# A change to a kernel

A Trainium2 kernel in Tile. Each change is traced through the code before it is run; then its result is given, and at the end why.

## The inputs

From the reference program:

~~~python
D_MODEL = 1024
BATCH = 1
SEQ = 256
DEPTH = 2
GRID_W = 64
CTX_LEN = 256
N_MIXERS = 2
CHUNK = 64
EPS = 1e-6
N_ADA = 6
M_HEADS = 4
M_DV = D_MODEL // M_HEADS
M_DK = M_DV // 2
M_CONV = 3
M_QK = M_HEADS * M_DK
M_V = M_HEADS * M_DV
M_PROJ = 2 * M_QK + 2 * M_V + 4 * M_HEADS
H_HEADS = 8
H_DK = 128
H_DV = D_MODEL // H_HEADS
H_K = H_HEADS * H_DK
H_V = H_HEADS * H_DV
H_PROJ = 3 * H_K + 2 * H_V
N_EXPERTS = 16
N_GROUPS = 4
E_PER_GROUP = N_EXPERTS // N_GROUPS
TOP_K = 2
D_EXPERT = 512
N_MLSTM = (DEPTH + 1) // 2
N_HGRN = DEPTH // 2
kernel_name = 'hybrid_mlstm_hgrn2_moe_dit'
_drawn_inputs = setup_inputs
def setup_inputs(seed: int = 0) -> dict:
    key = jax.random.key(seed)
    ks = iter(jax.random.split(key, 32))
    f32 = jnp.float32
    def w(shape, fan_in, scale=1.0):
        return (scale * fan_in ** -0.5) * jax.random.normal(next(ks), shape, f32)
    def gain(shape):
        return 1.0 + 0.05 * jax.random.normal(next(ks), shape, f32)
    def small(shape, s=0.02):
        return s * jax.random.normal(next(ks), shape, f32)
    forget_base = jnp.linspace(3.0, 6.0, M_HEADS, dtype=f32)
    zeros_h = jnp.zeros((M_HEADS,), f32)
    gate_base = jnp.concatenate([zeros_h, forget_base, zeros_h, forget_base])
    return {
        'x': jax.random.normal(next(ks), (BATCH, SEQ, D_MODEL), f32),
        'c': jax.random.normal(next(ks), (BATCH, D_MODEL), f32),
        'ctx': jax.random.normal(next(ks), (BATCH, CTX_LEN, D_MODEL), f32),
        'c_ctx': jax.random.normal(next(ks), (D_MODEL,), f32),
        'ada_w': w((DEPTH, D_MODEL, N_ADA * D_MODEL), D_MODEL, 0.5),
        'ada_b': small((DEPTH, N_ADA * D_MODEL)),
        'norm_mix_g': gain((DEPTH, D_MODEL)),
        'norm_ffn_g': gain((DEPTH, D_MODEL)),
        'final_g': gain((D_MODEL,)),
        'm_w_in': w((N_MLSTM, D_MODEL, M_PROJ), D_MODEL),
        'm_conv_w': w((N_MLSTM, M_CONV, 2 * M_QK), M_CONV),
        'm_conv_b': small((N_MLSTM, 2 * M_QK)),
        'm_gate_b': gate_base + small((N_MLSTM, 4 * M_HEADS), 0.1),
        'm_head_g': gain((N_MLSTM, M_V)),
        'm_w_out': w((N_MLSTM, M_V, D_MODEL), M_V),
        'h_w_in': w((N_HGRN, D_MODEL, H_PROJ), D_MODEL),
        'h_lower_bounds': small((DEPTH, 2 * H_K), 0.1),
        'h_head_g': gain((N_HGRN, H_V)),
        'h_w_out': w((N_HGRN, H_V, D_MODEL), H_V),
        'router_w': w((D_MODEL, N_EXPERTS), D_MODEL),
        'router_bias': small((N_EXPERTS,), 0.01),
        'e_w_gate': w((DEPTH, N_EXPERTS, D_MODEL, D_EXPERT), D_MODEL),
        'e_w_up': w((DEPTH, N_EXPERTS, D_MODEL, D_EXPERT), D_MODEL),
        'e_w_down': w((DEPTH, N_EXPERTS, D_EXPERT, D_MODEL), D_EXPERT),
    }
def setup_inputs(seed=0):
    import zlib
    import numpy as np
    out = dict(_drawn_inputs(seed))
    spreads = {}
    factors = {'m_conv_b': 8.0, 'm_head_g': 3.044, 'h_lower_bounds': 8.0, 'h_head_g': 2.81}
    for name, (base, spread) in spreads.items():
        noise = np.random.default_rng([zlib.crc32(name.encode()), seed]).standard_normal(out[name].shape)
        drawn = base * np.exp(spread * noise) if base else spread * noise
        out[name] = __import__('jax').numpy.asarray(drawn.astype(out[name].dtype))
    for name, factor in factors.items():
        out[name] = (out[name] * factor).astype(out[name].dtype)
    return out
~~~

## The kernel

This version passes the check below. Parts that the changes do not touch are left out, as marked.

~~~python
import math
from contextlib import ExitStack
import concourse.bass as bass
import concourse.tile as tile
from concourse import mybir
from concourse.masks import make_identity
import concourse._compat as _compat
def _warn_once_fixed(msg, *args, **kwargs):
    kwargs.pop("level", None)
_compat.warn_once_per_call_stack = _warn_once_fixed
_compat.log.warn_once_per_call_stack = _warn_once_fixed
FT = mybir.dt.float32
FR = mybir.dt.float32r
I32 = mybir.dt.int32
U32 = mybir.dt.uint32
AF = mybir.ActivationFunctionType
OP = mybir.AluOpType
AX = mybir.AxisListType
ET = mybir.EngineType
PSUM = bass.MemoryType.PSUM
DRAM = bass.MemoryType.DRAM
D = 1024
KT = 8
# ... lines 24 to 30 stand in the diff
    def __init__(self, tc, st):
        self.tc, self.nc = tc, tc.nc
        nc = self.nc
        self.const = st.enter_context(tc.tile_pool(name="const", bufs=1))
        self.wp = st.enter_context(tc.tile_pool(name="wp", bufs=NW))
        self.res = st.enter_context(tc.tile_pool(name="res", bufs=1))
        self.wk = st.enter_context(tc.tile_pool(name="wk", bufs=2))
        self.ps = st.enter_context(tc.tile_pool(name="ps", bufs=2, space=PSUM))
        self.dr = st.enter_context(tc.tile_pool(name="dr", bufs=1, space=DRAM))
        self.wx = {}
        self.plan, self.loaded, self.free = [], 0, 0
        self.queue, self.limit, self.later = [], None, []
        self.units, self.ready, self.la = [], [], 1
    def constants(self):
# ... lines 45 to 50 left out
        nc.gpsimd.affine_select(out=self.upper, in_=self.ones, pattern=[[1, 128]], compare_op=OP.is_gt,
                                fill=0.0, base=0, channel_multiplier=-1)
    def psum(self, tag, shape=(128, 512)):
        return self.ps.tile(list(shape), FT, name=tag, tag=tag, bufs={"mm": 4, "s": 2, "bc": 2}[tag])
    def add(self, key, src, shape, pool="p"):
        self.plan.append((key, src, shape, pool))
    def pump(self):
        while self.loaded < (len(self.plan) if self.limit is None else self.limit):
            key, src, shape, pool = self.plan[self.loaded]
            if pool != "p" and pool not in self.wx:
                return
            if sum(1 for e in self.plan[self.free:self.loaded] if e[3] == pool) >= SLOTS[pool]:
                return
            t = self.slot(pool)
            v = t[:, 0:shape[0] * shape[1]].rearrange("p (k n) -> p k n", k=shape[0])
# ... lines 66 to 73 left out
    def slot(self, pool):
        return (self.wp if pool == "p" else self.wx[pool]).tile([128, 4096], FT, name="w", tag="w")
    def take(self, key):
        self.pump()
        i = [q[0] for q in self.queue].index(key)
        return self.queue.pop(i)[1]
    def done(self, n=1):
        self.free += n
        self.pump()
# ... lines 83 to 94 left out
    def prep_unit(self, pool=False):
        key, fn, last = self.units.pop(0)
# ... lines 97 to 121 left out
        for _ in range(n):
# ... lines 123 to 129 left out
    def vector_loads(self, c, c_ctx, norm_mix_g, norm_ffn_g, conv_w, conv_b, m_head_g, h_head_g, lower):
# ... lines 131 to 136 left out
        for a, src in (("c", c_ctx[None, :]), (1, c), ("nm", norm_mix_g), ("nf", norm_ffn_g), ("cw", conv_w),
# ... lines 138 to 142 left out
            R, o, eng = (self.R[0], o, nc.sync) if o < 4 else (self.R[1], o - 4, nc.gpsimd)
# ... lines 144 to 168 left out
    def ada0_bias(self):
        nc = self.nc
        ab = self.ab0 = self.wk.tile([128, 512], FT, name="ab", tag="ab", bufs=2)
# ... lines 172 to 175 left out
    def ada0(self, norm):
        nc, ab = self.nc, self.ab0
# ... lines 178 to 198 left out
    def ada_bias(self, l, g):
        nc = self.nc
        ab = self.wk.tile([128, 512], FT, name="ab", tag="ab", bufs=2)
# ... lines 202 to 206 left out
    def ada(self, l, g, ahead=None):
        nc = self.nc
        ab = self.bias.pop(0)
# ... lines 210 to 245 left out
    def row(self, l, i, vec, t, eng=None):
        (eng or self.nc.gpsimd).dma_start(t, self.MD[l][i, vec * D:(vec + 1) * D].partition_broadcast(128))
        return t
    def rstd(self, xs, n, outs=None):
        return self.rsqrt(self.sumsq(xs, outs or [self.junk(n)] * len(xs)), 1.0 / n, len(xs))
# ... lines 251 to 257 left out
        return self.wk.tile([128, 256], mybir.dt.bfloat16, name="junk", tag="junk", bufs=1)[:, 0:n]
# ... lines 259 to 268 left out
    def normT(self, l, S, cols=False, dg=None):
# ... lines 270 to 273 left out
        fs = [t[:, i // 2, (i % 2) * 512:(i % 2 + 1) * 512].rearrange("p (a b) -> p a b", a=2) for i in range(4)]
        self.hT = hi, lo
        early = dg is None
        if early:
            dg = t[:, 3, 0:512].rearrange("p (a b) -> p a b", a=4)
# ... lines 279 to 310 left out
        last = None
        for c, g in enumerate(todo):
# ... lines 313 to 316 left out
            last = new
            if early and g[0] == 1 or g is todo[-1]:
                second(*last)
                last = None
# ... lines 321 to 366 left out
    def gates(self, p):
# ... lines 368 to 370 left out
        z, e, zero, RT, F = [gt[:, 512 * i:512 * i + 512] for i in range(5)]
        F = F[0:36]
# ... lines 373 to 425 left out
        for _ in self.tok_proj(hT, range(4), ps):
# ... lines 427 to 443 left out
    def m_core(self, h, q, k, V, H):
        nc, mp = self.nc, self.mp
        nm, Wt, pos = [], [], ({}, {})
# ... lines 447 to 455 left out
        for s in range(4):
            if s % 2 == 0:
                yield
            S = self.psum("s", [128, 512])
            nc.tensor.matmul(S, k[:, s * 128:(s + 1) * 128], q, start=True, stop=True)
            for d in range(2):
                W = Wt[d]
# ... lines 463 to 498 left out
        for _ in self.tok_proj(hT, js, ps):
# ... lines 500 to 616 left out
        sx, tx = [self.wk.tile([128, 512], I32, name=n, tag="t2")[:, 0:128] for n in ("sx", "tx")]
        nc.gpsimd.iota(sx, pattern=[[0, 128]], base=0, channel_multiplier=1)
        nc.gpsimd.iota(tx, pattern=[[1, 128]], base=0, channel_multiplier=0)
# ... lines 620 to 630 left out
    def h_proj(self, h, hT, out):
        nc, hq = self.nc, self.hq
        v = nc.vector
        X = hq.tile([128, 2, 512], FT, name="X", tag="X", bufs=2)
        T = hq.tile([128, 3, 256], FT, name="T", bufs=2)
# ... lines 636 to 638 left out
        for a in range(3):
# ... lines 640 to 661 left out
            P = f[:, 256:512]
# ... lines 663 to 671 left out
    def h_core(self, h, pr, I, O):
        nc, hq = self.nc, self.hq
        v = nc.vector
        X, T, Kc, q = pr
        hs = slice(h * 128, (h + 1) * 128)
# ... lines 677 to 679 left out
        def prep(a):
            hh = 1 << a
            nb = 256 // hh
            T = tl[-1]
# ... lines 684 to 723 left out
        p0 = level(0)
# ... lines 725 to 738 left out
        T = tl[-1]
# ... lines 740 to 762 left out
    def moe_consts(self, router_w, router_bias):
# ... lines 764 to 771 left out
        nc.gpsimd.iota(ei, pattern=[[1, NE]], base=0, channel_multiplier=0)
        nc.gpsimd.iota(si, pattern=[[0, 2], [1, 64]], base=0, channel_multiplier=0)
        nc.gpsimd.iota(ci, pattern=[[64, 128]], base=0, channel_multiplier=0)
        nc.gpsimd.iota(bi, pattern=[[64, 8], [0, NE]], base=0, channel_multiplier=0)
# ... lines 776 to 778 left out
        nc.vector.tensor_scalar(self.e512, ei[0:1, None, :].to_broadcast([1, 4, NE]), 512.0, None, op0=OP.mult)
        self.iotaS = c.tile([128, 128], FT, name="iotaS")
        nc.vector.tensor_copy(self.iotaS, si)
# ... lines 782 to 792 left out
    def router_consts(self, l):
# ... lines 794 to 797 left out
        p = self.psum("s", [128, 2, 32])
        for i in range(2):
            nc.vector.tensor_tensor(rwG[:, i], self.rw, G[:, i][:, :, None].to_broadcast([128, KT, 32]), op=OP.mult)
            for k in range(KT):
                nc.tensor.matmul(p[:, i], self.modc[l][:, 3, i, k:k + 1].to_broadcast([128, 128]), self.rw[:, k],
                                 start=k == 0, stop=k == KT - 1)
        nc.vector.tensor_copy(cst, p[:, :, 0:NE])
    def route(self, l, S, side, rows):
        nc, wk, mo, v = self.nc, self.h2p, self.mo, self.nc.vector
        J = len(S)
        T = self.T = J * 128
        pi = wk.tile([128, 2, J], I32, name="pi", bufs=1)
        pb = wk.tile([128, 2, J], FT, name="pb", bufs=1)
        nc.gpsimd.iota(pi, pattern=[[T, 2], [128, J]], base=-4096, channel_multiplier=1)
        nc.gpsimd.tensor_copy(pb, pi)
        lg = wk.tile([128, 128], FT, name="lg", bufs=1)
        nc.scalar.activation(lg[:32 * J], self.lgT[:32 * J], AF.Copy)
        ss = wk.tile([128, J], FT, name="ss", bufs=1)
        v.tensor_reduce(ss, self.ssq, axis=AX.X, op=OP.add)
        r = self.rsqrt(ss, 1.0 / D, J)
        nc.scalar.preload_act_table(AF.Sigmoid)
        p = self.psum("s", [128, 128])
        nc.tensor.transpose(p[:, :32 * J], lg[:32 * J], self.ident[:32 * J, :32 * J])
        s = wk.tile([128, J, NE], FT, name="val", bufs=1)
        for j in range(J):
# ... lines 823 to 829 stand in the diff
                nc.scalar.activation(hs[j], hs[j], AF.Copy, scale=r[:, j:j + 1])
# ... lines 831 to 837 stand in the diff
        bc = lambda a: a[:, None, :].to_broadcast([128, J, NE])
        sel = wk.tile([128, J, NE], FT, name="sel", bufs=1)
        v.tensor_tensor(sel, s, bc(self.rb), op=OP.add)
        q = sel.rearrange("p j (g a b) -> p (j g) a b", g=4, a=2)
        hi = wk.tile([128, J * 4, 2], FT, name="rhi", bufs=1)
# ... lines 843 to 852 left out
        def first_max(x, n, oh, rank):
            m = wk.tile([128, J], FT, name="fm", bufs=2)
            e = wk.tile([128, J, n], FT, name=f"fe{n}", bufs=2)
            mb = lambda: m[:, :, None].to_broadcast([128, J, n])
            v.tensor_reduce(m, x, axis=AX.X, op=OP.max)
            v.tensor_tensor(e, x, mb(), op=OP.is_ge)
            v.tensor_tensor(e, e, rank[:, None, :].to_broadcast([128, J, n]), op=OP.mult)
# ... lines 860 to 864 left out
        gb = lambda a: a[:, :, :, None].to_broadcast([128, J, 4, 4])
# ... lines 866 to 874 left out
        p = self.psum("s", [128, 128])
        pp = p[:, :J * NE]
        nc.tensor.matmul(pp, self.upper, M.rearrange("p j e -> p (j e)"), start=True, stop=False)
        for j in range(J - 1):
            nc.tensor.matmul(p[:, (j + 1) * NE:J * NE].rearrange("p (j e) -> p j e", e=NE), self.ones,
                             M[:, j][:, None, :].to_broadcast([128, J - 1 - j, NE]), start=False, stop=False)
# ... lines 881 to 884 left out
        v.tensor_tensor(x, oh, s[:, None].to_broadcast([128, 2, J, NE]), op=OP.mult)
# ... lines 886 to 888 left out
        v.tensor_tensor(w, w, d[:, None, :].to_broadcast([128, 2, J]), op=OP.mult)
        modulated(J - 1)
        x = wk.tile([128, 2, J, NE], FT, name="rx", bufs=2)
        v.tensor_tensor(x, oh, pp.rearrange("p (j e) -> p j e", e=NE)[:, None].to_broadcast([128, 2, J, NE]), op=OP.mult)
        qi = wk.tile([128, 2, J], I32, name="qi", bufs=1)
# ... lines 894 to 919 stand in the diff
        A = hp.tile([128, 2, J, 128], FT, name="A")
        B = hp.tile([128, 2, J, 128], FT, name="B")
        kj = [(k, j) for k in range(2) for j in range(J)]
        p2 = self.psum("s", [128, 3, 128])
        for k, j in kj:
            v.tensor_scalar(A[:, k, j], self.iotaS, sf[:, k, j:j + 1], None, op0=OP.is_equal)
            v.tensor_scalar(B[:, k, j], self.iotaC, cf[:, k, j:j + 1], pb[:, k, j:j + 1], op0=OP.is_equal, op1=OP.mult)
# ... lines 927 to 929 left out
        ix = mo.tile([128, 2, NE * 8], I32, name="slotix", bufs=1)
        f0 = hp.tile([128, 128], FT, name="f0")
        f1 = hp.tile([128, 128], FT, name="f1")
        v.tensor_scalar(f0, p2[:, 0], float(T - 4096), -2.0 * T, op0=OP.is_ge, op1=OP.mult)
# ... lines 934 to 937 left out
        NB = T // 64
        fl = wk.tile([1, NB, NE], FT, name="flf", bufs=1)
        self.fl = mo.tile([1, NB, NE], I32, name="fl", bufs=1)
        self.lv = mo.tile([1, NE], I32, name="lv", bufs=1)
        self.anym = mo.tile([1, 1], I32, name="anym", bufs=1)
        v.tensor_tensor(fl, p[0:1, None, 64:64 + NE].to_broadcast([1, NB, NE]), self.blk[:, :NB], op=OP.is_gt)
        v.tensor_tensor(self.lv, fl[:, 1], fl[:, 2], op=OP.add)
        with nc.allow_low_precision(reason="zero or one"):
            v.tensor_reduce(self.anym, fl[:, self.NP], axis=AX.X, op=OP.max)
        v.tensor_copy(self.fl, fl)
        fh = wk.tile([1, NB, NE], FT, name="fhf", bufs=1)
        self.fh = mo.tile([1, NB, NE], I32, name="fh", bufs=1)
        v.tensor_scalar(fh, self.blk[:, :NB], 32.0, None, op0=OP.add)
        v.tensor_tensor(self.fh, p[0:1, None, 64:64 + NE].to_broadcast([1, NB, NE]), fh, op=OP.is_gt)
        self.late = mo.tile([1, 1], I32, name="late", bufs=1)
        v.tensor_tensor(self.late, self.fl[:, 1, NE - 1:], self.anym, op=OP.max)
        self.tk = mo.tile([128, NE * 8], FT, name="tk", bufs=1)
# ... lines 955 to 965 stand in the diff
                    v.tensor_scalar(B[:, k, j], self.iotaC, cf[:, k, j:j + 1], w[:, k, j:j + 1], op0=OP.is_equal,
                                    op1=OP.mult)
        yield
        for i in sorted(set(side)):
            sj = [(k, j) for k, j in kj if side[j] == i]
            for k, j in sj:
                nc.tensor.matmul(p2[:, 1 + i], A[:, k, j], B[:, k, j], start=(k, j) == sj[0], stop=(k, j) == sj[-1])
# ... lines 973 to 988 stand in the diff
        return self.yt[b][e % len(self.yt[b])]
    def gather(self, e, b, x=None):
        nc = self.nc
        a = e * 8 + b
        nc.gpsimd.indirect_dma_start(
            out=self.xtile(e, b) if x is None else x, out_offset=None,
            in_=self.H2.rearrange("t (h c) -> (t h) c", h=2),
            in_offset=bass.IndirectOffsetOnAxis(ap=self.ix[:, 0, a:a + 1], axis=0),
            bounds_check=2 * self.T - 1, oob_is_err=False)
    def scatter(self, e, b):
        c = e * 8 + b
        self.nc.gpsimd.memset(self.spacer, 0.0)
        i = self.nc.gpsimd.indirect_dma_start(
            out=self.F[self.l].rearrange("t (h c) -> (t h) c", h=2),
            out_offset=bass.IndirectOffsetOnAxis(ap=self.ix[:, 1, c:c + 1], axis=0),
            in_=self.ytile(e, b), in_offset=None,
            bounds_check=4 * self.T - 1, oob_is_err=False)
# ... lines 1006 to 1011 stand in the diff
        for q in range(4):
            nc.tensor.transpose(p[:, q * 128:(q + 1) * 128], x[:, q * 128:(q + 1) * 128], self.ident)
        xT = (self.ml if b else self.mo).tile([128, 4, 128], FT, name=f"xT{b}", bufs=1 if b else 2)
        nc.scalar.activation(xT.rearrange("p a b -> p (a b)"), p, AF.Copy)
        return xT
    def gate_up(self, W, xT, arm=0, few=False, mid=None):
        nc = self.nc
        p = self.psum("s" if arm else "mm")
        g = 32 if few else 64
        n = 8 * g
        for k in range(KT):
            if mid and k == KT // 2:
                next(mid)
            x = xT[:, k % 4, (k // 4) * 64:(k // 4) * 64 + g]
            for i in range(0, 128, g):
                nc.tensor.matmul(p[i:i + g, 0:n], x, W[i // 64][:, k, i * 8 % 512:i * 8 % 512 + n],
                                 start=k == 0, stop=k == KT - 1)
        a = (self.ml if arm else self.mo).tile([64, 512], FT, name=f"sg{arm}", bufs=1)[:, 0:n]
# ... lines 1030 to 1032 left out
    def downT(self, a, arm=0):
        nc = self.nc
        pt = self.psum("s" if arm else "bc")
        n = a.shape[1] // 128
        for f in range(n):
            nc.tensor.transpose(pt[:, f * 64:(f + 1) * 64], a[:, f * 128:(f + 1) * 128], self.ident[:64, :64])
        aT = (self.ml.tile([128, 256], FT, name=f"aT{arm}") if arm else
              self.wk.tile([128, 512], FT, name="aT", tag="t2"))[:, 0:64 * n].rearrange("p (a b) -> p a b", a=n)
        nc.scalar.activation(aT, pt[:, 0:64 * n].rearrange("p (a b) -> p a b", a=n), AF.Copy)
        return aT
    def downM(self, W, aT, arm=False):
        p = self.psum("s" if arm else "mm")
        few = aT.shape[1] == 2
        g = 32 if few else 64
        n = 8 * g
        for f in range(4):
            x = aT[:, f % 2, f // 2 * 32:f // 2 * 32 + 32] if few else aT[:, f]
            for i in range(128 // g):
                self.nc.tensor.matmul(p[g * i:g * i + g, 0:n], x, W[2][:, f, i * n:(i + 1) * n],
                                      start=f == 0, stop=f == 3)
        return p
    def weigh(self, p, e, b, y=None, few=False):
        v = self.nc.vector
        c = e * 8 + b
        y = self.ytile(e, b) if y is None else y
        part = [(slice(64 * h, 64 * h + 32), slice(256 * q, 256 * q + 256), slice(64 * h + 32 * q, 64 * h + 32 * q + 32))
                for h in range(2) for q in range(2)] if few else [(slice(0, 128), slice(0, 512), slice(0, 128))]
        z = self.wk.tile([128, 512], FT, name="ze", tag="t3") if 0 in self.g2 else None
        for r, x, o in part:
            q = p[o, 0:x.stop - x.start]
            v.scalar_tensor_tensor(y[r, x], q, self.sw[r, 1, c:c + 1], self.g2[1][r, x], op0=OP.mult, op1=OP.mult)
            if 0 in self.g2:
                v.scalar_tensor_tensor(z[r, x], q, self.sw[r, 0, c:c + 1], self.g2[0][r, x], op0=OP.mult, op1=OP.mult)
        if 0 in self.g2:
            for h in range(0, 128, 64) if few else (0,):
                r = slice(h, h + 32) if few else slice(0, 128)
                v.tensor_tensor(y[r], y[r], z[r], op=OP.add)
    def arms(self, f, n, engines):
        nc = self.nc
        eng = dict(g=(ET.Pool, nc.gpsimd), p=(ET.PE, nc.tensor), a=(ET.Activation, nc.scalar), v=(ET.DVE, nc.vector))
        return self.tc.Switch({eng[x][0]: eng[x][1].value_load(f, min_val=0, max_val=n - 1) for x in engines}, n)
    def moves(self, move, e, engines="g"):
        for arm in self.arms(self.lv[:, e:e + 1], 3, engines):
            for b in range(1, 1 + arm):
# ... lines 1077 to 1083 stand in the diff
        nc = self.nc
        y = self.ytile(e, b) if y is None else y
        P = self.choice(e, b) if P is None else P
        for j, s in enumerate(self.S):
            if before:
                before(j)
            for h in range(2):
                p = self.psum("s" if b else "mm")
                o = slice(64 * h, 64 * h + 64)
                nc.tensor.matmul(p, P[o, j * 128:(j + 1) * 128], y[o], start=True, stop=True)
                x = s[:, h * 512:(h + 1) * 512]
                nc.vector.tensor_tensor(x, x, p, op=OP.add)
            if after:
                after(j)
    def more(self, W, e, b):
        if b >= self.T // 64:
            return
        for arm in self.arms(self.fl[:, b, e:e + 1], 2, "gpav"):
            if arm == 1:
                if W is None:
# ... lines 1104 to 1156 stand in the diff
                self.done(3)
    def moe_chunks(self, l, wg, wu, wd):
        r = lambda w: w.rearrange("(k p) f -> p k f", p=128)
        for i in range(3 * NE):
# ... lines 1161 to 1172 stand in the diff
        o = self.F[l].rearrange("(p r) (h c) -> p (r h) c", p=128, c=512)
        self.nc.scalar.dma_start(o, z[:, None, :].to_broadcast(list(o.shape)))
# ... lines 1175 to 1184 stand in the diff
                for i in sorted(set(side)):
                    rows[3, i] = self.row(l, i, 3, self.h2p.tile([128, D], FT, name=f"r3{i}"), nc.sync)
                    t = self.g2[i] = self.mo.tile([128, 512], FT, name=f"g2{i}", bufs=1)
# ... lines 1188 to 1236 stand in the diff
            if next(o, others) is others:
# ... lines 1238 to 1255 stand in the diff
            if a == 1:
                n.m_chunk(m_w_in[0], 0)
        for h in range(5):
            for a in range(4):
                if h < 4 and a == (1, 2, 2, 2)[h]:
                    if h < 3:
                        n.m_chunk(m_w_in[0], h + 1)
                    else:
                        n.col_chunk(("mo", 0), m_w_in[0], 2048)
                n.ada_chunk(*ada[h], a, ada_w)
        n.col_chunk(("mo", 1), m_w_in[0], 2560)
        for h in range(2):
            n.col_chunk(("mw", h), m_w_out[0], h * 512)
        n.moe_chunks(0, e_w_gate, e_w_up, e_w_down)
# ... lines 1270 to 1277 left out
        n.moe_chunks(1, e_w_gate, e_w_up, e_w_down)
        SS = [n.res.tile([128, 2, D], FT, name=f"S{i}") for i in range(2)]
        S = [SS[j // 2][:, j % 2] for j in range(4)]
        rr = ExitStack()
        with ExitStack() as ph:
            n.sp = [ph.enter_context(pool("sp", 3))]
            n.la = 2
            n.hp = ph.enter_context(pool("hp", 1))
            mp = ExitStack()
            n.mp = mp.enter_context(pool("mp", 1))
# ... lines 1288 to 1290 left out
            load = lambda j: nc.sync.dma_start(S[j], (ctx, x)[j // 2][0, (j % 2) * 128:(j % 2 + 1) * 128])
# ... lines 1292 to 1297 left out
            next(vl)
            n.limit = 1
# ... lines 1300 to 1351 left out
            for _ in range(2):
                n.prep_unit(True)
            gt = n.gates(ps[0])
            next(gt)
# ... lines 1356 to 1358 left out
            for h in range(4):
# ... lines 1360 to 1365 left out
                for cr in tail + cores:
                    for _ in cr:
                        pass
                if h == 0:
                    H = n.hp.tile([128, 4, D], FT, name="H", tag="H")
                cores = [n.m_core(h, *o, H)]
            tail = [n.ada(*ada[4])]
            for u in range(4):
                g = n.gate(H, hT, range(4), 4, u)
                for _ in range(2):
                    next(g)
                    for cr in tail + cores:
                        next(cr, None)
                if u == 1:
                    for cr in tail + cores:
                        for _ in cr:
                            pass
                if u == 3:
                    next(g)
# ... lines 1385 to 1387 left out
                    next(ro)
                for _ in g:
                    pass
            mp.close()
            n.zero_rows(0)
            n.G1[1] = n.scaled(1, 1, n.ROWS["nm"] + 1)
            rp = rr.enter_context(pool("rr0", 1, "right"))
            rt = ExitStack()
            n.rt = rt.enter_context(pool("rt0", 1, "right"))
            n.hs = [rp.tile([128, D], FT, name=f"hs{j}") for j in range(4)]
            n.rows = {(4, i): n.row(0, i, 4, n.rt.tile([128, D], FT, name=f"r4{i}")) for i in range(2)}
            g = n.hp.tile([128, 4, D], FT, name="g1", tag="H")
# ... lines 1400 to 1412 stand in the diff
            n.la = 1
            n.hp = ph.enter_context(pool("hp1", 1))
            hq = ExitStack()
            n.hq = hq.enter_context(pool("hq", 1))
            for h in range(2):
# ... lines 1418 to 1424 left out
            for i, _ in enumerate(n.normT(1, S, True, dg=dg)):
# ... lines 1426 to 1428 left out
            I = n.hp.tile([128, 4, D], FT, name="I", tag="H")
            H = SS[0]
            for u in range(4):
                ps = []
                for _ in n.tok_proj(hT, range(4), ps):
                    pass
                for i, p in enumerate(ps):
                    nc.scalar.activation(I[:, 2 * i:2 * i + 2, u * 256:(u + 1) * 256],
                                         p.rearrange("p (j n) -> p j n", j=2), AF.Copy)
                if u == 0:
                    n.hgrn_consts()
            cores = []
            for h in range(8):
# ... lines 1442 to 1448 stand in the diff
                for cr in cores:
                    next(cr, None)
            n.la = 2
            while len(n.ready) < 2:
                n.prep_unit()
# ... lines 1454 to 1456 left out
            next(ro)
            for _ in gs:
                pass
            hq.close()
            n.alt = True
            n.sp = [hq.enter_context(pool("sp2", 1))] + n.sp * 2
            rp = rr.enter_context(pool("rr1", 1, "right"))
            rt = ExitStack()
            n.rt = rt.enter_context(pool("rt1", 1, "right"))
            n.hs = [rp.tile([128, D], FT, name=f"hs{j}") for j in range(2)]
            n.rows = {(4, 1): n.row(1, 1, 4, n.rt.tile([128, D], FT, name="r41"))}
            g1 = n.row(1, 1, 2, n.rt.tile([128, D], FT, name="g1"))
# ... lines 1469 to 1487 stand in the diff
def kernel(**inputs):
    import numpy as _np
    import concourse.bacc as _bacc
    from concourse.bass_utils import run_bass_kernel_spmd as _run
    nc = _bacc.Bacc("TRN2", target_bir_lowering=False, num_devices=1)
    arrays, args = {}, []
    for name in _INS:
        a = _np.ascontiguousarray(inputs[name])
        arrays[f"in_{name}_dram"] = a
        args.append(nc.dram_tensor(f"in_{name}_dram", a.shape, mybir.dt.from_np(a.dtype), kind="ExternalInput").ap())
# ... lines 1498 to 1502 left out
~~~

## The check

Each version is built for the chip and then run in the instruction-level simulator with its race detector on. The run must end, and the outputs must be finite and agree with the reference within bounds. A version can fail by a data race, a semaphore race, a deadlock, NaN or inf, wrong values, a read of memory that it has not written, or a refusal by the build. The simulator fills memory that was never written with NaN and refuses most reads of bytes that still belong to an earlier tile. Tile gives a tile its slot at its first write; tiles of one tag take their slots in the order in which the code first writes them, while other ready work may be reordered; a deadlock over slots is found when the kernel is built.

## Change 1, to the kernel above

~~~diff
--- before.py
+++ after.py
@@ -24,7 +24,7 @@
 NE = 16
 EPS = 1e-6
 NW = 4
-SLOTS = dict(p=NW, x=2, y=1)
+SLOTS = dict(p=NW, x=2, y=1, z=2)
 def view(t, off, dims):
     return bass.AP(tensor=t.tensor, offset=t.offset + off, ap=[list(t.ap[0])] + dims)
 class Net:
@@ -823,7 +823,8 @@
             v.scalar_tensor_tensor(s[:, j], p[:, 32 * j:32 * j + NE], r[:, j:j + 1], self.cst[l][:, side[j]],
                                    op0=OP.mult, op1=OP.add)
         nc.scalar.activation(s, s, AF.Sigmoid)
-        self.H2 = self.dr.tile([T, D], FT, name=f"H2_{l}")
+        if not self.chip:
+            self.H2 = self.dr.tile([T, D], FT, name=f"H2_{l}")
         hs = self.hs
         def modulated(j):
             if j < J - 1:
@@ -831,7 +832,8 @@
                 nc.gpsimd.tensor_tensor(hs[j], hs[j], rows[3, side[j]], op=OP.add)
             else:
                 v.scalar_tensor_tensor(hs[j], hs[j], r[:, j:j + 1], rows[3, side[j]], op0=OP.mult, op1=OP.add)
-            nc.sync.dma_start(self.H2[j * 128:(j + 1) * 128], hs[j])
+            if not self.chip:
+                nc.sync.dma_start(self.H2[j * 128:(j + 1) * 128], hs[j])
         for j in range(J - 1):
             modulated(j)
         self.warm(7 + J // 2)
@@ -894,26 +896,15 @@
         qs = wk.tile([128, 2, J], I32, name="qs", bufs=1)
         with nc.allow_low_precision(reason="whole numbers below 2^13"):
             v.tensor_reduce(qi, x, axis=AX.X, op=OP.add)
+        self.pos = mo.tile([128, 2, J], FT, name="pos", bufs=1)
+        v.tensor_copy(self.pos, qi)
+        x0 = self.pickM(0, 0, self.pickP(0, 0))
         v.tensor_scalar(qs, qi, 63, None, op0=OP.bitwise_and)
         sf = wk.tile([128, 2, J], FT, name="qsf", bufs=1)
         cf = wk.tile([128, 2, J], FT, name="qcf", bufs=1)
         v.tensor_copy(sf, qs)
         v.scalar_tensor_tensor(cf, qs, -1.0, qi, op0=OP.mult, op1=OP.add)
         hp = self.h2p
-        t = wk.tile([128, 2, J], FT, name="p0t", bufs=1)
-        v.tensor_scalar(t, cf, 0.0, 1024.0, op0=OP.is_gt, op1=OP.mult)
-        v.tensor_tensor(t, t, sf, op=OP.add)
-        P = hp.tile([128, J, 64], FT, name="P0")
-        p0 = self.psum("bc")
-        for j in range(J):
-            v.tensor_scalar(P[:, j], self.iotaS[:, 0:64], t[:, 0, j:j + 1], None, op0=OP.is_equal)
-        for j in range(J):
-            v.scalar_tensor_tensor(P[:, j], self.iotaS[:, 0:64], t[:, 1, j:j + 1], P[:, j], op0=OP.is_equal, op1=OP.add)
-            for h in range(2):
-                nc.tensor.matmul(p0[64 * h:64 * h + 64], P[:, j], hs[j][:, h * 512:(h + 1) * 512], start=j == 0,
-                                 stop=j == J - 1)
-        x0 = self.xtile(0, 0)
-        nc.scalar.activation(x0, p0, AF.Copy)
         self.x0 = self.xpose(x0, 0)
         for j in range(J):
             nc.tensor.matmul(p[:, 64:64 + NE], self.ones, M[:, j], start=j == 0, stop=j == J - 1)
@@ -955,11 +946,12 @@
         v.tensor_scalar(self.tk, ix[:, 0], self.half, None, op0=OP.subtract)
         self.sw = mo.tile([128, 2, 128], FT, name="sw", bufs=1)
         self.scat = []
-        self.moves(self.gather, 0)
-        for e in range(1, self.AHEAD):
-            self.gather(e, 0)
-        for e in range(1, self.MORE):
-            self.moves(self.gather, e)
+        if not self.chip:
+            self.moves(self.gather, 0)
+            for e in range(1, self.AHEAD):
+                self.gather(e, 0)
+            for e in range(1, self.MORE):
+                self.moves(self.gather, e)
         for i in sorted(set(side)):
             for k, j in kj:
                 if side[j] == i:
@@ -973,16 +965,28 @@
             nc.scalar.activation(self.sw[:, i], p2[:, 1 + i], AF.Copy)
     NP, AHEAD, MORE = 3, 3, 2
     def moe_tiles(self, late=False):
+        nc = self.nc
         if late:
-            tiles = lambda name, n: [self.ml.tile([128, 512], FT, name=f"{name}{i}") for i in range(n)]
-            self.yt = [tiles("ya", 3), tiles("yb", 2), tiles("yc", 1)]
+            if self.chip:
+                v = [self.spare[:, i, h * 512:(h + 1) * 512] for i in range(2) for h in range(2)]
+                self.yt = [v[:2], v[2:3], v[3:]]
+            else:
+                tiles = lambda name, n: [self.ml.tile([128, 512], FT, name=f"{name}{i}") for i in range(n)]
+                self.yt = [tiles("ya", 3), tiles("yb", 2), tiles("yc", 1)]
             for x in sum(self.yt[1:], []):
-                self.nc.gpsimd.memset(x, 0.0)
+                nc.gpsimd.memset(x, 0.0)
             return
         tiles = lambda name, n: [self.mo.tile([128, 512], FT, name=f"{name}{i}", bufs=1) for i in range(n)]
+        if self.chip:
+            self.xg = [tiles("xa", 2), *[tiles("xb", 1)] * 2]
+            self.tokens(self.mo.tile([128, self.T], I32, name="it2", bufs=1))
+            return
         self.xg = [tiles("xa", self.AHEAD + 1), tiles("xb", self.MORE + 1), tiles("xc", self.MORE + 1)]
         for x in sum(self.xg, []):
-            self.nc.gpsimd.memset(x, 0.0)
+            nc.gpsimd.memset(x, 0.0)
+    def tokens(self, t):
+        self.it2 = t
+        self.nc.gpsimd.iota(t, pattern=[[2, self.T]], base=0, channel_multiplier=0)
     def xtile(self, e, b):
         return self.xg[b][e % len(self.xg[b])]
     def ytile(self, e, b):
@@ -1006,6 +1010,28 @@
         for x in self.scat:
             self.tc.declare_no_dep(i.ins, x.ins, reason="rows of other tokens or choices")
         self.scat.append(i)
+    def pickP(self, e, b):
+        v, J = self.nc.vector, self.T // 128
+        t = self.pos
+        if e or b:
+            t = self.wk.tile([128, 2, J], FT, name="pt")
+            v.tensor_scalar(t, self.pos, -512.0 * e - 64.0 * b, None, op0=OP.add)
+        E = self.wk.tile([128, 512], FT, name="pe", tag="ab")[:, 0:J * 128].rearrange("p (k s) -> p k s", s=64)
+        v.tensor_tensor(E, self.iotaS[:, None, 0:64].to_broadcast([128, 2 * J, 64]),
+                        t.rearrange("p k j -> p (k j)")[:, :, None].to_broadcast([128, 2 * J, 64]), op=OP.is_equal)
+        P = E[:, 0:J]
+        v.tensor_tensor(P, P, E[:, J:], op=OP.add)
+        return P
+    def pickM(self, e, b, P):
+        p = self.psum("s" if b else "bc")
+        J = self.T // 128
+        for j in range(J):
+            for h in range(2):
+                self.nc.tensor.matmul(p[64 * h:64 * h + 64], P[:, j], self.hs[j][:, h * 512:(h + 1) * 512], start=j == 0,
+                                      stop=j == J - 1)
+        x = self.xtile(e, b)
+        self.nc.scalar.activation(x, p, AF.Copy)
+        return x
     def xpose(self, x, b):
         nc = self.nc
         p = self.psum("s" if b else "bc")
@@ -1077,7 +1103,10 @@
                 move(e, b)
     def choice(self, e, b):
         c = e * 8 + b
-        P = self.xtile(e + 1, b)[:, 0:self.T] if b < self.NP else self.xg[1][2][:, 0:self.T]
+        if self.chip:
+            P = self.mo.tile([128, self.T], FT, name="cl" if e == NE - 1 and b == 0 else "ch", bufs=1)
+        else:
+            P = self.xtile(e + 1, b)[:, 0:self.T] if b < self.NP else self.xg[1][2][:, 0:self.T]
         self.nc.vector.tensor_scalar(P, self.it2, self.tk[:, c:c + 1], None, op0=OP.is_equal)
         return P
     def combine(self, e, b, y=None, P=None, before=None, after=None):
@@ -1104,53 +1133,73 @@
                     W = []
                     for i, w in enumerate(self.ew):
                         n = w.shape[2]
-                        t = self.slot("xxy"[i]).rearrange("p (k n) -> p k n", n=n)
+                        t = self.slot(("x", "x", "z" if self.chip else "y")[i]).rearrange("p (k n) -> p k n", n=n)
                         self.nc.gpsimd.dma_start(t, w[e].rearrange("(k p) f -> p k f", p=128))
                         W.append(t)
                 x, y = self.xg[2][0], self.yt[2][0]
-                self.gather(e, b, x)
+                if self.chip:
+                    x = self.pickM(2, 2, self.pickP(e, b))
+                else:
+                    self.gather(e, b, x)
                 a = self.gate_up(W, self.xpose(x, 1), 1)
                 self.weigh(self.downM(W, self.downT(a, 1), True), e, b, y)
                 self.combine(e, b, y)
                 self.more(W, e, b + 1)
-    def blocks(self, W, e, b, a):
+    def blocks(self, W, e, b, t):
         if b + 1 == self.NP:
-            self.weigh(self.downM(W, self.downT(a, b), True), e, b)
+            self.finish(W, e, b, t)
             return
         for arm in self.arms(self.fl[:, b + 1, e:e + 1], 2, "pav"):
             if arm == 0:
-                self.weigh(self.downM(W, self.downT(a, b), b > 0), e, b)
+                self.finish(W, e, b, t)
             else:
-                x = self.xpose(self.xtile(e, b + 1), b + 1)
-                t = self.downT(a, b)
+                x = self.pickM(e, b + 1, self.pickP(e, b + 1)) if self.chip else self.xtile(e, b + 1)
+                x = self.xpose(x, b + 1)
                 for many in self.arms(self.fh[:, b + 1, e:e + 1], 2, "pav"):
                     a2 = self.gate_up(W, x, b + 1, not many)
-                    self.weigh(self.downM(W, t, b > 0), e, b)
+                    self.finish(W, e, b, t)
+                    t2 = self.downT(a2, b + 1)
                     if many:
-                        self.blocks(W, e, b + 1, a2)
+                        self.blocks(W, e, b + 1, t2)
                     else:
-                        self.weigh(self.downM(W, self.downT(a2, b + 1), True), e, b + 1, few=True)
+                        self.finish(W, e, b + 1, t2, True)
+    def finish(self, W, e, b, t, few=False):
+        self.weigh(self.downM(W, t, b > 0), e, b, few=few)
+        if self.chip and b:
+            self.combine(e, b)
     def experts(self, l, route):
-        nc = self.nc
+        nc, chip = self.nc, self.chip
         nxt = self.x0
         for e in range(NE):
             xT = nxt
             W = [self.take(("e", l, e, i)) for i in range(3)]
+            if chip:
+                P = self.pickP(e + 1, 0) if e + 1 < NE else None
+                C = self.choice(e - 1, 0) if e else None
             a = self.gate_up(W, xT, mid=None if e else route)
             if e == 0:
                 next(route, None)
                 yield
+            if chip:
+                x = self.pickM(e + 1, 0, P) if e + 1 < NE else None
+                if e:
+                    self.combine(e - 1, 0, P=C)
+                t = self.downT(a)
+                nxt = self.xpose(x, 0) if e + 1 < NE else None
+                self.blocks(W, e, 0, t)
+                if e + 1 < NE:
+                    self.done(3)
+                continue
             if e + self.AHEAD < NE:
                 self.gather(e + self.AHEAD, 0)
             if e + self.MORE < NE:
                 self.moves(self.gather, e + self.MORE)
             if e == NE - 1:
                 self.limit = None
-                self.it2 = self.xg[0][1].bitcast(I32)[:, 0:self.T]
-                nc.gpsimd.iota(self.it2, pattern=[[2, self.T]], base=0, channel_multiplier=0)
+                self.tokens(self.xg[0][1].bitcast(I32)[:, 0:self.T])
             if e + 1 < NE:
                 nxt = self.xpose(self.xtile(e + 1, 0), 0)
-            self.blocks(W, e, 0, a)
+            self.blocks(W, e, 0, self.downT(a))
             if e + 1 < NE:
                 self.scatter(e, 0)
                 self.moves(self.scatter, e)
@@ -1161,12 +1210,13 @@
             e, m = divmod(i, 3)
             w = (wg, wu, wd)[m][l, e]
             n = w.shape[1]
-            self.add(("e", l, e, m), [(slice(0, n), r(w))], (4096 // n, n), "ppppxxy"[i % 7])
-        T = self.F[l].shape[0] // 2
-        for c in range(T // 256):
-            self.add(("F", l, c), [(slice((2 * j + k) * D, (2 * j + k + 1) * D),
-                                    self.F[l][k * T + (2 * c + j) * 128:k * T + (2 * c + j + 1) * 128][:, None, :])
-                                   for j in range(2) for k in range(2)], (1, 4096))
+            self.add(("e", l, e, m), [(slice(0, n), r(w))], (4096 // n, n), ("ppppxxy", "ppppxxzz")[l][i % (7 + l)])
+        if l in self.F:
+            T = self.F[l].shape[0] // 2
+            for c in range(T // 256):
+                self.add(("F", l, c), [(slice((2 * j + k) * D, (2 * j + k + 1) * D),
+                                        self.F[l][k * T + (2 * c + j) * 128:k * T + (2 * c + j + 1) * 128][:, None, :])
+                                       for j in range(2) for k in range(2)], (1, 4096))
     def zero_rows(self, l):
         z = self.wk.tile([128, 512], FT, name="z", tag="t3")
         self.nc.gpsimd.memset(z, 0.0)
@@ -1175,10 +1225,14 @@
     def moe_layer(self, l, S, side, pools, ew):
         nc = self.nc
         J = len(S)
+        chip = self.chip = l not in self.F
+        self.T = J * 128
         self.ew = [w[l] for w in ew]
         with ExitStack() as ph:
             self.mo = ph.enter_context(self.pool(f"mo{l}", 2))
             self.wx["x"] = ph.enter_context(self.pool(f"wx{l}", SLOTS["x"]))
+            if chip:
+                self.wx["z"] = ph.enter_context(self.pool(f"wz{l}", SLOTS["z"]))
             self.l, self.S = l, S
             with self.pool(f"h2{l}", 1, "right") as self.h2p:
                 rows, self.g2 = {}, {}
@@ -1188,49 +1242,61 @@
                     for h in range(2):
                         nc.sync.dma_start(t[64 * h:64 * h + 64], self.MD[l][i, 5 * D + h * 512:5 * D + (h + 1) * 512]
                                           .partition_broadcast(64))
-                self.limit = next(i for i, e in enumerate(self.plan) if e[0] == ("F", l, 0))
+                if not chip:
+                    self.limit = next(i for i, e in enumerate(self.plan) if e[0] == ("F", l, 0))
                 self.pump()
                 self.moe_tiles()
                 route = self.route(l, S, side, rows)
                 next(route)
                 experts = self.experts(l, route)
                 next(experts)
-            pools.close()
+            if not chip:
+                pools.close()
             self.ml = ph.enter_context(self.pool(f"ml{l}", 1))
-            self.wx["y"] = ph.enter_context(self.pool(f"wy{l}", SLOTS["y"], "right"))
+            if not chip:
+                self.wx["y"] = ph.enter_context(self.pool(f"wy{l}", SLOTS["y"], "right"))
             self.moe_tiles(late=True)
             for _ in experts:
                 pass
             self.done(3)
-            fs = [self.take(("F", l, c))[:, 0].rearrange("p (j k d) -> p j k d", j=2, k=2) for c in range(J // 2)]
-            fs = [f[:, j] for f in fs for j in range(2)]
+            fs = None
+            if not chip:
+                fs = [self.take(("F", l, c))[:, 0].rearrange("p (j k d) -> p j k d", j=2, k=2) for c in range(J // 2)]
+                fs = [f[:, j] for f in fs for j in range(2)]
             P = self.choice(NE - 1, 0)
-            for arm in self.arms(self.late, 2, "gpav"):
+            for arm in self.arms(self.anym if chip else self.late, 2, "gpav"):
                 if arm == 1:
-                    self.moves(self.combine, NE - 1, "pv")
+                    if not chip:
+                        self.moves(self.combine, NE - 1, "pv")
                     for arm in self.arms(self.anym, 2, "gpav"):
                         if arm == 1:
                             for e in range(NE):
                                 self.more(None, e, self.NP)
+            if chip:
+                self.last()
             nc.scalar.preload_act_table(AF.Sqrt)
             self.warm(3)
             rs = []
-            dg = self.wk.tile([128, J, 128], FT, name="dg", tag="t3")
+            dg = None if chip else self.wk.tile([128, J, 128], FT, name="dg", tag="t3")
             def after(j):
-                if j > 1 or j == 1 and J == 2:
+                if j > 1 or j == 1 and chip:
                     i = 2 * len(rs)
-                    r = self.rstd(S[i:i + 2], D, [self.xg[1][k].bitcast(mybir.dt.bfloat16) for k in range(2)])
-                    for k in range(2):
+                    r = self.rstd(S[i:i + 2], D, [self.xg[not chip][1].bitcast(mybir.dt.bfloat16)] * 2)
+                    for k in range(0 if chip else 2):
                         nc.vector.tensor_scalar(dg[:, i + k], self.ident, r[:, k:k + 1], None, op0=OP.mult)
                     rs.append(r)
             def before(j):
                 for k in range(2):
-                    eng = nc.gpsimd if (j, k) in ((1, 0), (3, 0)) or J > 2 and (j, k) == (1, 1) else nc.vector
+                    eng = nc.gpsimd if (j, k) in ((1, 0), (3, 0), (1, 1)) else nc.vector
                     eng.tensor_tensor(S[j], S[j], fs[j][:, k], op=OP.add)
-            self.combine(NE - 1, 0, P=P, before=before, after=after)
-            self.done(J // 2)
+            self.combine(NE - 1, 0, P=P, before=None if chip else before, after=after)
+            if chip:
+                self.last(rs[0])
+                pools.close()
+            else:
+                self.done(J // 2)
             self.wx = {}
-            return rs, dg
+            return dg
 def weave(main, others):
     for _ in main:
         for o in list(others):
@@ -1238,18 +1304,13 @@
                 others.remove(o)
 def body(tc, x, c, ctx, c_ctx, ada_w, ada_b, norm_mix_g, norm_ffn_g, final_g, m_w_in, m_conv_w, m_conv_b, m_gate_b,
          m_head_g, m_w_out, h_w_in, h_lower_bounds, h_head_g, h_w_out, router_w, router_bias, e_w_gate, e_w_up,
-         e_w_down, out, dump=None):
+         e_w_down, out):
     nc = tc.nc
-    def done(name):
-        if dump == name:
-            for j in range(4):
-                nc.sync.dma_start(out[j * 128:(j + 1) * 128], S[j])
-        return dump == name
     with ExitStack() as st:
         n = Net(tc, st)
         st.enter_context(tc.manual_schedule())
         pool = n.pool = lambda name, bufs, side="left": tc.tile_pool(name=name, bufs=bufs, side=side, reuse_waits="tile")
-        n.F = [n.dr.tile([2 * T, D], FT, name=f"F{l}") for l, T in enumerate((512, 256))]
+        n.F = {0: n.dr.tile([1024, D], FT, name="F0")}
         ada = [(0, 1), (0, 2), (1, 0), (1, 1), (1, 2)]
         for a in range(4):
             n.ada0_chunk(a, ada_w)
@@ -1400,13 +1461,8 @@
             g1 = [n.row(0, i, 2, g[:, i]) for i in range(2)]
             n.out_proj(ro, yT, S, [g1[j // 2] for j in range(4)], 0, (0, 0, 1, 1))
             rt.close()
-        if done("mix0"):
-            rr.close()
-            return
         n.limit = next(i for i, e in enumerate(n.plan) if e[0][0] == "F")
-        _, dg = n.moe_layer(0, S, (0, 0, 1, 1), rr, (e_w_gate, e_w_up, e_w_down))
-        if done("moe0"):
-            return
+        dg = n.moe_layer(0, S, (0, 0, 1, 1), rr, (e_w_gate, e_w_up, e_w_down))
         rr = ExitStack()
         with ExitStack() as ph:
             n.sp = [ph.enter_context(pool("sp1", 2))]
@@ -1442,7 +1498,6 @@
                 o = []
                 weave(n.h_proj(h, hT, o), cores)
                 cores.append(n.h_core(h, o, I, H))
-            n.zero_rows(1)
             gs = n.gates_silu(H, hT)
             for _ in range(9):
                 next(gs)
@@ -1469,19 +1524,21 @@
             n.out_proj(ro, yT, S[2:], [g1, g1], 1, (1, 1))
             rt.close()
             hq.close()
-        if done("mix1"):
-            rr.close()
-            return
-        r, _ = n.moe_layer(1, S[2:], (1, 1), rr, (e_w_gate, e_w_up, e_w_down))
-        if done("moe1"):
-            return
-        with pool("fin", 1) as fp:
-            fg = fp.tile([128, D], FT, name="fg")
-            nc.scalar.dma_start(fg, final_g.partition_broadcast(128))
-            os = [fp.tile([128, D], FT, name=f"o{j}") for j in range(2)]
-            for j, o in enumerate(os):
-                nc.vector.scalar_tensor_tensor(o, S[2 + j], r[0][:, j:j + 1], fg, op0=OP.mult, op1=OP.mult)
-                (nc.sync, nc.scalar)[j].dma_start(out[j * 128:(j + 1) * 128], o)
+        def last(r=None):
+            fg = [n.xg[k][0] for k in (0, 1)]
+            if r is None:
+                for h, f in enumerate(fg):
+                    nc.sync.dma_start(f, final_g[h * 512:(h + 1) * 512].partition_broadcast(128))
+                return
+            for h in range(2):
+                x = slice(h * 512, (h + 1) * 512)
+                for j in range(2):
+                    nc.vector.scalar_tensor_tensor(S[2 + j][:, x], S[2 + j][:, x], r[:, j:j + 1], fg[h], op0=OP.mult,
+                                                   op1=OP.mult)
+                    (nc.sync, nc.scalar)[j].dma_start(out[j * 128:(j + 1) * 128, x], S[2 + j][:, x])
+        n.spare = SS[0]
+        n.last = last
+        n.moe_layer(1, S[2:], (1, 1), rr, (e_w_gate, e_w_up, e_w_down))
 _INS = ['x', 'c', 'ctx', 'c_ctx', 'ada_w', 'ada_b', 'norm_mix_g', 'norm_ffn_g', 'final_g', 'm_w_in', 'm_conv_w',
         'm_conv_b', 'm_gate_b', 'm_head_g', 'm_w_out', 'h_w_in', 'h_lower_bounds', 'h_head_g', 'h_w_out', 'router_w',
         'router_bias', 'e_w_gate', 'e_w_up', 'e_w_down']
~~~

### Trace

1. Hunks in order.
 - `SLOTS` gains `z=2`.
 - `route`: no `H2` tile or DMA when `chip`; `pos`, `pickP` and `pickM` replace the `P0` code; gathers are skipped.
 - `moe_tiles`: chip has `xa`×2, one `xb` under both `xg[1]` and `xg[2]`, `it2`, and `yt` as views of `spare`.
 - New `pickP` (wk tags `pt`, `ab`) and `pickM` (PSUM `bc`/`s`).
 - `choice`: tiles `ch`/`cl`.
 - `more`, `blocks`, `finish`, `experts`: combine at once instead of scatter.
 - `moe_chunks`: `ppppxxzz`, and F chunks only for layer 0.
 - `moe_layer`: pool `wz1`, `pools` closed late, junk tiles changed, `last`.
 - `body`: `F` is a dict, `zero_rows(1)` is gone, and `last` writes the output from `S`.

2. Does `pickP(0,0)` equal the old `P0`? The old code compared the iota with `sf + 1024*(cf>0)`, so it matched only when `qi` is in 0..63. The new code compares `pos`, a float copy of `qi`, with 0..63. These agree. For expert 5, block 1 it subtracts 2560+64, consistent with ids `c = e*8+b` in units of 64. `E` is `[128, 2J, 64]`: J=4 gives 512 columns, filling the `ab` tile exactly, and J=2 gives 256. With `(k j)` order, `E[:, 0:J]` is choice 0 and `E[:, J:]` is choice 1. The sum is correct.

3. Is `hs` complete and still alive in `pickM`? `modulated(J - 1)` is issued before the call. Later experts read `self.hs[j]`, held by `rr1`; `pools.close()` for chip comes after the last expert. The `h2p` pool closes after `next(experts)`; `pos`, `tk` and `sw` are `mo` tiles, and `P` is in wk. Nothing from `h2p` is read afterwards.

4. PSUM in `pickM`. For j=0 and j=1, the outputs are partitions 0:64 and 64:128. Each half's `start` clears its own quadrants, which is the per-quadrant zero region that the Trainium skill's PSUM page gives. Both halves are written before the full `[128,512]` copy.

5. Expert trips.
 - e=0: `pickP(1,0)`, `gate_up` with the route in the middle, yield, then `pickM(1,0)` into `xa1`, `downT`, `xpose`, `blocks`.
 - e=7: `choice(6,0)` takes `ch`; `pickM` fills `xa0`; `combine(6,0)` reads `yt[0][0]`; `blocks` writes `yt[0][1]`.
 - e=15: no next `P` or `x`; `combine(14,0)`; `blocks` leaves `yt[0][1]` for the final combine, whose `P` is `cl`.
 
 Is `ch` held across another `ch`? `combine(e-1,0,P=C)` reads it before `blocks` allocates one. `more` asks for `ch` while `cl` is live, and the different tag closes that. `P` in `ab` has two slots and no second claim before its `pickM`.

6. `blocks`: the `aT` from `downT(a)` uses tag `t2`; it is read by `finish(W, e, 0, t)` before anything could need that slot twice. In the deeper arms, `aT1` is read by `finish(...,1,...)` before `aT2` is written. The `s` banks of `pickM`, `xpose`, `gate_up`, `downT`, `downM` and `combine` are each evacuated before two newer ones are needed.

7. Are the engines in each Switch sufficient? The `pav` arms contain `pickP` (vector), matmuls, `AF.Copy` on scalar, `choice` on vector and `combine` on tensor and vector. No Pool instruction sits inside. `more` uses `gpav`, with its weight loads on gpsimd. At that point `done(3)` has freed all expert slots, and two `x` and one `z` suffice.

8. Unwritten bytes. A `few` arm writes only rows 0:32 and 64:96 of `y`, yet `combine` reads all 128. For b=1 and 2 these are `v[2]` and `v[3]`, memset by `for x in sum(self.yt[1:], [])`, so the remaining rows are finite and their `P` entries are zero. `yt[0]` is not memset, but b=0 always writes 128 rows. `xb` needs no memset, since `pickM` copies the whole bank. `it2` is written in `tokens` before any `choice`.

9. Every token block combined once? b=1,2 in `finish`; b=0 one expert later; b=3 through `more(None, e, self.NP)` under `anym`. T=256 gives at most four blocks. Expert 15, b=0 comes last. No contribution is lost or doubled, and all adds to `S` are on vector.

10. `spare` is `SS[0]`, formerly `H`. Its readers `gates_silu` and `readout` precede the layer, and Tile orders the memsets after them. `S[2:]` lives in `SS[1]`, so the views do not touch the residual.

11. The tail. `last()` loads `fg` into `xa0` and `xb`; expert 15 used `xa1`, and `xb`'s readers are earlier arms. `rstd` junk is `xg[False][1]`, `xa1`, after its `xpose`. Both sums share that junk, a tracked overwrite. Layer 0 uses `xg[1][1]`, which exists with three tiles, while its `P` is `xg[0][0]`. `after(1)` runs after both blocks of `S` are final; `last(rs[0])` then scales and stores each half. `fg` is a tracked DMA write before the vector read.

12. The load plan. `ppppxxzz` needs 4+2+2 slots, and `i % 8` cycles over 48 chunks. Expert e needs three chunks out of eight resident. `wz1` and `wx1` open before `pump`. F1 chunks and the matching `done(J // 2)` vanish together. The layer-0 `limit` still finds `("F",0,0)` and is cleared at e=15. The pump's DMA lines are left out.

13. Space, against layer 0, which fits. In the late phase, layer 1 adds 16 KiB net for `wz` over `wy` and 8 for retained `hs`. It drops 12 of y tiles, 14 of x tiles and 2 of `g2`, and adds 3 for `it2`, `ch`, `cl`: about 1 KiB less. In the route phase it adds 32 for `wz`. It drops 8 of `hs`, 4 of `r3`, 4 of `A`/`B`, 2 of `g2`, 11 net of mo tiles, and smaller J-sized tiles worth a few KiB. That is about level with layer 0. The full total cannot be formed from the printed lines, so a refusal for space stays possible.

14. Weighing: no certain fault was met. The leading residual risk is space in layer 1's route, then the unseen DMA choice in `pump`. The riskiest new access is `combine` reading the partly written `y` after a `few` arm, closed by the memset over `self.yt[1:]`. The forecast is that this version passes.

Verdict before the run: it passes the check (chance of passing: 77 in 100).

### Result

The version passed the check.

## Why change 1 passed

A near version deadlocked:

~~~text
DeadlockException: Deadlock detected!
Tile ch_32925 (needed by I-32789, BassTileSwitchBlock from kernel.py::1267) is waiting for a slot of tag 'ch' (without tag= or offset=, a tile's tag is its name) of pool 'mo1' (bufs=2); only 1 of that tag's slots is held (by ch_32751), but this control-flow block can't start until as many are free as its body uses.
If the tiles on a line above must be live at the same time, raise bufs= for their tag or give some of them another tag.
  line 1556, in kernel: with tile.TileContext(nc) as tc:
~~~

From that version to this one:

~~~diff
--- before.py
+++ after.py
@@ -1105,5 +1105,5 @@
         c = e * 8 + b
         if self.chip:
-            P = self.mo.tile([128, self.T], FT, name="ch")
+            P = self.mo.tile([128, self.T], FT, name="cl" if e == NE - 1 and b == 0 else "ch", bufs=1)
         else:
             P = self.xtile(e + 1, b)[:, 0:self.T] if b < self.NP else self.xg[1][2][:, 0:self.T]
~~~

The weakest place is the tail. `P = self.choice(NE - 1, 0)` is written before the Switch on `self.anym` and read after it by `self.combine(NE - 1, 0, P=P, ...)`. That Switch holds the `more` calls, whose `combine` calls `choice` again, up to 16 times.

In the near version every choice had tag `ch` in pool `mo1` with bufs=2. By simple liveness two slots look enough: one for the early `P`, one for each overflow block in turn. The message gives the deciding rule: a control-flow block cannot start until as many slots are free as its body uses. Its body uses both. `ch_32751`, likely the early `P`, holds one and is released only by the combine behind the block, so the build finds a cycle. The waiting block is this Switch: the message places it at `kernel.py::1267`, and counting from the hunk header `+1242` puts `for arm in self.arms(self.anym if chip else self.late, 2, "gpav"):` on that line; the near version differs in one line for one, so its numbering is the same.

Here that one tile is named `cl`, and `ch` has bufs=1. The body needs one `ch`, and none is held at entry. One slot suffices earlier too: `self.combine(e - 1, 0, P=C)` precedes `self.blocks(W, e, 0, t)`, whose arms take `ch` again. The test `b == 0` keeps expert 15's inner blocks off `cl`.

The trace in hindsight. The forecast was right. Step 5 decided it: `ch` is read before `blocks` asks for it, and `cl` is a different tag during `more`. It did not state the reservation rule, by which even two `ch` slots fail. Step 4 is false in one detail: it says that the outputs for j=0 and j=1 are partitions 0:64 and 64:128. In `pickM` the half is chosen by `h`, in `p[64 * h:64 * h + 64]`, while `j` runs over the token tiles accumulated into both halves, with `start=j == 0`. Its conclusion about the zero regions holds with `h` in place of `j`. Recounted, step 13's late phase is 16+8+3-12-14-2 = -1 KiB and its route phase is 32-8-4-4-2-11 = +3 KiB before the smaller tiles. Step 8's zero entries of `P` rest on left-out lines that build the slot table, step 10's readers on left-out bodies, and step 12's transfers on the left-out part of `pump`. The result settles the space doubt in step 13 and shows that the load plan builds and ends in the simulator.

To carry over. When a tile is written before a Switch and read after it, and the Switch body takes tiles of the same tag, count the slots the body uses plus the one held across it; liveness in program order alone is too weak a test.
